# A change to a kernel

A Trainium2 kernel in Tile. Each change is traced through the code before it is run; then its result is given, and at the end why.

## The inputs

From the reference program:

~~~python
D_MODEL = 1024
BATCH = 1
SEQ = 1024
DEPTH = 2
MIX_WIDTH = D_MODEL
MLA_WIDTH = D_MODEL // 2
SGU_WIDTH = D_MODEL // 4
POOL_WIDTH = D_MODEL // 4
MLA_HEADS = 4
V_HEAD = MLA_WIDTH // MLA_HEADS
QK_NOPE = 64
QK_ROPE = 32
QK_HEAD = QK_NOPE + QK_ROPE
Q_LORA = D_MODEL // 4
KV_LORA = D_MODEL // 8
ROPE_THETA = 10000.0
Q_BLOCK = 128
SGU_HEADS = 4
SGU_HEAD_DIM = SGU_WIDTH // SGU_HEADS
CHUNK = 128
POOL_WINDOWS = (2, 4, 8, 16)
POOL_GROUPS = len(POOL_WINDOWS)
POOL_GROUP_DIM = POOL_WIDTH // POOL_GROUPS
IN_WIDTH = Q_LORA + KV_LORA + QK_ROPE + 2 * SGU_WIDTH + POOL_WIDTH
FFN_HIDDEN = -(-8 * D_MODEL // (3 * 256)) * 256
EPS = 1e-6
kernel_name = "hybrid_mla_sgu_pool_block"
_drawn_inputs = setup_inputs
def setup_inputs(seed: int = 0) -> dict:
    key = jax.random.key(seed)
    ks = jax.random.split(key, 24)
    f32 = jnp.float32
    def dense(k, shape, fan_in):
        return jax.random.normal(k, shape, f32) * fan_in ** -0.5
    def gain(k, shape):
        return 1.0 + 0.01 * jax.random.normal(k, shape, f32)
    x = jax.random.normal(ks[0], (BATCH, SEQ, D_MODEL), f32)
    start = jax.random.randint(ks[1], (BATCH, 1), 0, 4096, dtype=jnp.int32)
    positions = start + jnp.arange(SEQ, dtype=jnp.int32)[None, :]
    return {
        "x": x,
        "positions": positions,
        "g_mix_norm": gain(ks[2], (DEPTH, D_MODEL)),
        "w_in": dense(ks[3], (DEPTH, D_MODEL, IN_WIDTH), D_MODEL),
        "g_q_lat": gain(ks[4], (DEPTH, Q_LORA)),
        "w_q_up": dense(ks[5], (DEPTH, Q_LORA, MLA_HEADS * QK_HEAD), Q_LORA),
        "g_kv_lat": gain(ks[6], (DEPTH, KV_LORA)),
        "w_kv_up": dense(ks[7], (DEPTH, KV_LORA, MLA_HEADS * (QK_NOPE + V_HEAD)), KV_LORA),
        "g_q_head": gain(ks[8], (DEPTH, QK_HEAD)),
        "g_k_head": gain(ks[9], (DEPTH, QK_HEAD)),
        "g_sgu_v": gain(ks[10], (DEPTH, SGU_WIDTH)),
        "w_spatial": dense(ks[11], (DEPTH, SGU_HEADS, CHUNK, CHUNK), CHUNK),
        "b_spatial": 1.0 + 0.01 * jax.random.normal(ks[12], (DEPTH, SGU_HEADS, CHUNK), f32),
        "w_pool": dense(ks[13], (DEPTH, POOL_GROUPS, POOL_GROUP_DIM, POOL_GROUP_DIM), POOL_GROUP_DIM),
        "pool_scale": 1.0 + 0.1 * jax.random.normal(ks[14], (DEPTH, POOL_WIDTH), f32),
        "g_out_mla": gain(ks[15], (DEPTH, MLA_WIDTH)),
        "g_out_sgu": gain(ks[16], (DEPTH, SGU_WIDTH)),
        "g_out_pool": gain(ks[17], (DEPTH, POOL_WIDTH)),
        "w_out": dense(ks[18], (DEPTH, MIX_WIDTH, D_MODEL), MIX_WIDTH),
        "g_ffn_norm": gain(ks[19], (DEPTH, D_MODEL)),
        "w_gate": dense(ks[20], (DEPTH, D_MODEL, FFN_HIDDEN), D_MODEL),
        "w_up": dense(ks[21], (DEPTH, D_MODEL, FFN_HIDDEN), D_MODEL),
        "w_down": dense(ks[22], (DEPTH, FFN_HIDDEN, D_MODEL), FFN_HIDDEN),
    }
def setup_inputs(seed=0):
    import zlib
    import numpy as np
    out = dict(_drawn_inputs(seed))
    spreads = {}
    factors = {'g_mix_norm': 4.443,
     'g_q_lat': 8.0,
     'g_kv_lat': 5.007,
     'g_q_head': 8.0,
     'g_k_head': 8.0,
     'g_sgu_v': 52.609,
     'b_spatial': 40.169,
     'g_out_mla': 22.897,
     'g_out_sgu': 30.277,
     'g_out_pool': 31.849,
     'g_ffn_norm': 7.823}
    for name, (base, spread) in spreads.items():
        noise = np.random.default_rng([zlib.crc32(name.encode()), seed]).standard_normal(out[name].shape)
        drawn = base * np.exp(spread * noise) if base else spread * noise
        out[name] = __import__('jax').numpy.asarray(drawn.astype(out[name].dtype))
    for name, factor in factors.items():
        out[name] = (out[name] * factor).astype(out[name].dtype)
    return out
~~~

## The kernel

This version passes the check below.

~~~python
import math
from contextlib import ExitStack
import numpy as np
import concourse.bass as bass
import concourse.tile as tile
from concourse import mybir
from concourse._compat import with_exitstack
F32 = mybir.dt.float32
F32R = mybir.dt.float32r
I32 = mybir.dt.int32
AF = mybir.ActivationFunctionType
ALU = mybir.AluOpType
AX = mybir.AxisListType
PSUM = bass.MemoryType.PSUM
P = 128
L = 2
T = 1024
D = 1024
NK = D // P
TH = 512
NH = 4
QK = 96
NOPE = 64
ROPE = 32
VH = 128
FT = 22
GROUPS = [2, 4, 4, 4, 4, 4]
EPS = 1e-6
SCALE = 1.0 / math.sqrt(QK)
NEG = -3.0e38
C_MIX, C_FFN, C_OUT, C_LAT, C_Q, C_K, C_B, C_PS = 0, 8, 16, 24, 27, 28, 29, 33
NCOL = 35
def _pieces(n):
    from fractions import Fraction
    pi = Fraction(314159265358979323846264338327950288419716939937510582097494459230781640628620899, 10 ** 80)
    v = 1 / (2 * pi)
    out = []
    for _ in range(n):
        e = math.floor(math.log2(float(v)))
        q = Fraction(2) ** (e - 11)
        c = (v // q) * q
        out.append(float(c))
        v -= c
    return out
TURN = _pieces(5)
INV_FREQ = (1.0 / (np.float32(10000.0) ** (np.arange(16, dtype=np.float32) / np.float32(16)))).astype(np.float32)
MAGIC = 1.5 * 2.0 ** 23
@with_exitstack
def trunk_kernel(ctx, tc, xin, pos, cols, w1, w2, w3, wq, wkv, gsgu, grope, wsp, wpl, wo, wg, wu, wd2, wd4,
                 ident_in, keep_in, caus_in, invf_in, cnt_in, out):
    nc = tc.nc
    V, S, G, PE = nc.vector, nc.scalar, nc.gpsimd, nc.tensor
    def pool(name, bufs, **kw):
        return ctx.enter_context(tc.tile_pool(name=name, bufs=bufs, **kw))
    cst = pool("cst", 1)
    sb = pool("sb", 1)
    mmp = pool("mmp", 4, space=PSUM)
    sp = pool("sp", 2, space=PSUM)
    tp = pool("tp", 1, space=PSUM)
    op = pool("op", 1, space=PSUM)
    cnt = [0]
    def nm(s):
        cnt[0] += 1
        return f"{s}{cnt[0]}"
    def sbt(tag, shape, bufs, dt=F32):
        return sb.tile([P] + list(shape), dt, tag=tag, bufs=bufs, name=nm(tag))
    def big(shape=(2, 512), dt=F32):
        return sbt("xin", shape, 16, dt)
    def kvact(shape=(2, 512), dt=F32):
        return sbt("kv", shape, 10, dt)
    def two():
        return sbt("two", (512,), 3)
    def tmp3(shape):
        return sbt("tmp3", shape, 2)
    def small(n=8):
        return sbt("sm", (8,), 24)[:, :n]
    def mm():
        return mmp.tile([P, 512], F32, tag="mm", name=nm("mm"))
    def tb():
        return tp.tile([P, 512], F32, tag="t", name=nm("t"))
    def const(shape, src, name, dt=F32):
        t = cst.tile([P] + list(shape), dt, tag=name, name=name)
        nc.sync.dma_start(t, src)
        return t
    xt = {}
    for hf in range(2):
        for k in range(NK):
            xt[hf, k] = cst.tile([P, TH], F32, tag=f"x{hf}_{k}", name=f"x{hf}_{k}")
    col = []
    for l in range(L):
        col.append(const((NCOL,), cols[l], f"col{l}"))
    for k in range(NK):
        nc.sync.dma_start(xt[0, k], xin[k, 0])
        if k == 0:
            pass
    ident = const((P,), ident_in, "ident")
    for k in range(NK):
        nc.scalar.dma_start(xt[1, k], xin[k, 1])
    caus = const((P,), caus_in, "caus")
    keep = const((P,), keep_in, "keep")
    cntt = const((2, 16), cnt_in, "cntt")
    invf = const((16,), invf_in, "invf")
    post = const((8,), pos, "post", I32)
    half = cst.tile([P, 8], F32, tag="half", name="half")
    V.memset(half, -0.5)
    cosT = cst.tile([P, 8, 16], F32, tag="cosT", name="cosT")
    sinT = cst.tile([P, 8, 16], F32, tag="sinT", name="sinT")
    halo = cst.tile([P, 2, 16], F32, tag="halo", name="halo")
    def rsqrt(t, n):
        G.tensor_tensor(t, t, half[:, :n], op=ALU.pow)
    def split_w(dram, n):
        raw = sbt("wraw", (512,), 3)
        nc.sync.dma_start(raw[:, :n], dram)
        hl = sbt("whl", (2, 512), 4, F32R)
        S.copy(hl[:, 0, :n], raw[:, :n])
        V.tensor_tensor(hl[:, 1, :n], raw[:, :n], hl[:, 0, :n].bitcast(F32), op=ALU.subtract)
        return hl
    def split_scaled(hl, src, g):
        S.activation(hl[:, 0, :], src, AF.Copy, scale=g)
        V.scalar_tensor_tensor(hl[:, 1, :], src, g, hl[:, 0, :].bitcast(F32), op0=ALU.mult, op1=ALU.subtract)
    def mm3(ps, a, b, asl, bsl, first, last):
        PE.matmul(ps, lhsT=a[:, 0, asl], rhs=b[:, 0, bsl], start=first, stop=False)
        PE.matmul(ps, lhsT=a[:, 0, asl], rhs=b[:, 1, bsl], start=False, stop=False)
        PE.matmul(ps, lhsT=a[:, 1, asl], rhs=b[:, 0, bsl], start=False, stop=last)
    def sumsq(acc, src, first):
        if first:
            S.activation(acc, src, AF.Square)
        else:
            q = two()
            S.activation(q, src, AF.Square)
            V.tensor_add(acc, acc, q)
    def col_stats(acc, n):
        t = tb()
        for j in range(4):
            PE.transpose(t[:, j * P:(j + 1) * P], acc[:, j * P:(j + 1) * P], ident)
        r = small(4)
        V.reduce_sum(r, t.rearrange("p (j f) -> p j f", j=4), axis=AX.X)
        V.tensor_scalar(r, r, 1.0 / n, EPS, op0=ALU.mult, op1=ALU.add)
        rsqrt(r, 4)
        return r
    def row_bcast(r):
        t = tb()
        for j in range(4):
            PE.transpose(t[:, j * P:(j + 1) * P], r[:, j:j + 1].to_broadcast([P, P]), ident)
        o = sbt("rrow", (512,), 2)
        S.copy(o, t)
        return o
    def rope_tables():
        ang = two()[:, :128].rearrange("p (a b) -> p a b", a=8)
        pf = small(8)
        V.tensor_copy(pf, post)
        V.tensor_tensor(ang, pf.unsqueeze(2).to_broadcast([P, 8, 16]),
                        invf.unsqueeze(1).to_broadcast([P, 8, 16]), op=ALU.mult)
        ang = ang.rearrange("p a b -> p (a b)")
        ah = sbt("two", (512,), 3, F32R)
        V.tensor_copy(ah[:, :128], ang)
        ahf = ah[:, :128].bitcast(F32)
        V.tensor_tensor(ang, ang, ahf, op=ALU.subtract)
        pr = big((8, 128))
        rd = big((8, 128))
        tot = two()[:, :128]
        parts = [(ahf, c) for c in TURN[:4]] + [(ang, c) for c in TURN[:4]]
        for j, (a, c) in enumerate(parts):
            V.tensor_scalar(pr[:, j, :], a, c, None, op0=ALU.mult)
        def frac(p, r):
            V.tensor_scalar(r, p, MAGIC, None, op0=ALU.add)
            V.tensor_scalar(r, r, MAGIC, None, op0=ALU.subtract)
            V.tensor_tensor(p, p, r, op=ALU.subtract)
        frac(pr, rd)
        frac(pr, rd)
        V.reduce_sum(tot, pr.rearrange("p j f -> p f j"), axis=AX.X)
        for a, c in ((ahf, TURN[4]), (ang, TURN[4])):
            V.scalar_tensor_tensor(tot, a, c, tot, op0=ALU.mult, op1=ALU.add)
        r = rd[:, 0, :]
        frac(tot, r)
        S.activation(sinT.rearrange("p a b -> p (a b)"), tot, AF.Sin, scale=6.283185)
        V.tensor_scalar(tot, tot, 0.25, None, op0=ALU.add)
        frac(tot, r)
        S.activation(cosT.rearrange("p a b -> p (a b)"), tot, AF.Sin, scale=6.283185)
    def layer_consts(l):
        w = {}
        w["wq"] = const((2, 384), wq[l], "wq")
        w["wkv"] = const((768,), wkv[l], "wkv")
        w["gsgu"] = const((256,), gsgu[l], "gsgu")
        w["grope"] = const((2, 32), grope[l], "grope")
        w["wpl"] = const((2, 128), wpl[l], "wpl")
        w["wsp"] = const((4, 128), wsp[l], "wsp")
        V.tensor_tensor(w["wsp"], w["wsp"], keep.unsqueeze(1).to_broadcast([P, 4, P]), op=ALU.mult)
        return w
    def gcol(l, base, k, n=P):
        return col[l][:n, base + k:base + k + 1]
    def zin(l, hf, k):
        hl = sbt("zi", (2, 512), 2, F32R)
        split_scaled(hl, xt[hf, k], gcol(l, C_MIX, k))
        return hl
    def z1(l, hf):
        acc = sbt("acc", (512,), 3)
        ps = []
        for k in range(NK):
            sumsq(acc, xt[hf, k], k == 0)
            a = zin(l, hf, k)
            w = split_w(w1[l, k], 416)
            for t in range(4):
                if k == 0:
                    ps.append(mm())
                mm3(ps[t][:, :416], a, w, slice(t * P, (t + 1) * P), slice(0, 416), k == 0, k == NK - 1)
        r = col_stats(acc, D)
        lats = []
        ss = small(8)
        for t in range(4):
            lat = sbt("lat", (416,), 4)
            S.copy(lat, ps[t][:, :416])
            q = two()
            S.activation(q[:, :256], lat[:, :256], AF.Square, accum_out=ss[:, t:t + 1])
            S.activation(q[:, 256:384], lat[:, 256:384], AF.Square, accum_out=ss[:, 4 + t:5 + t])
            lats.append(lat)
        c = small(8)
        r2 = small(4)
        V.tensor_tensor(r2, r, r, op=ALU.mult)
        V.scalar_tensor_tensor(c[:, 0:4], ss[:, 0:4], 1.0 / 256, r2, op0=ALU.mult, op1=ALU.mult)
        V.scalar_tensor_tensor(c[:, 4:8], ss[:, 4:8], 1.0 / 128, r2, op0=ALU.mult, op1=ALU.mult)
        V.tensor_scalar(c, c, EPS, None, op0=ALU.add)
        rsqrt(c, 8)
        V.tensor_tensor(c[:, 0:4], c[:, 0:4], r, op=ALU.mult)
        V.tensor_tensor(c[:, 4:8], c[:, 4:8], r, op=ALU.mult)
        return lats, r, c
    def mla_proj(l, hf, w, lats, r, c, kts, vts, qts):
        for t in range(4):
            lat = lats[t]
            qk = big((8, 96))
            V.tensor_scalar(qk[:, 4:8, 64:96], lat[:, 384:416].unsqueeze(1).to_broadcast([P, 4, 32]),
                            r[:, t:t + 1], None, op0=ALU.mult)
            S.activation(lat[:, 0:256], lat[:, 0:256], AF.Copy, scale=c[:, t:t + 1])
            S.activation(lat[:, 256:384], lat[:, 256:384], AF.Copy, scale=c[:, 4 + t:5 + t])
            tps = tb()
            for j in range(3):
                PE.transpose(tps[:, j * P:(j + 1) * P], lat[:, j * P:(j + 1) * P], ident)
            lt = tmp3((3, 128))
            V.tensor_tensor(lt, tps[:, :384].rearrange("p (a b) -> p a b", a=3),
                            col[l][:, C_LAT:C_LAT + 3].unsqueeze(2).to_broadcast([P, 3, P]), op=ALU.mult)
            pq = mm()
            PE.matmul(pq[:, :384], lhsT=lt[:, 0, :], rhs=w["wq"][:, 0, :], start=True, stop=False)
            PE.matmul(pq[:, :384], lhsT=lt[:, 1, :], rhs=w["wq"][:, 1, :], start=False, stop=True)
            S.copy(qk[:, 0:4, :].rearrange("p a b -> p (a b)"), pq[:, :384])
            pk = mm()
            PE.matmul(pk[:, :256], lhsT=lt[:, 2, :], rhs=w["wkv"][:, 0:256], start=True, stop=True)
            V.tensor_copy(qk[:, 4:8, 0:64], pk[:, :256].rearrange("p (a b) -> p a b", a=4))
            pv = mm()
            PE.matmul(pv, lhsT=lt[:, 2, :], rhs=w["wkv"][:, 256:768], start=True, stop=True)
            pair = hf * 2 + t // 2
            if t % 2 == 0:
                vts[pair] = kvact()
                kts[pair] = kvact((4, 256))
                qts[pair] = kvact((4, 256)) if hf == 0 else big((4, 256))
            S.copy(vts[pair][:, t % 2, :], pv)
            sq = tmp3((8, 96))
            S.activation(sq, qk, AF.Square)
            rs = small(8)
            V.reduce_sum(rs, sq, axis=AX.X)
            V.tensor_scalar(rs, rs, 1.0 / QK, EPS, op0=ALU.mult, op1=ALU.add)
            rsqrt(rs, 8)
            V.tensor_tensor(qk, qk, rs.unsqueeze(2).to_broadcast([P, 8, QK]), op=ALU.mult)
            xr = qk[:, :, 64:96]
            V.tensor_tensor(qk[:, 0:4, 64:96], qk[:, 0:4, 64:96],
                            w["grope"][:, 0:1, :].to_broadcast([P, 4, 32]), op=ALU.mult)
            V.tensor_tensor(qk[:, 4:8, 64:96], qk[:, 4:8, 64:96],
                            w["grope"][:, 1:2, :].to_broadcast([P, 4, 32]), op=ALU.mult)
            tt = hf * 4 + t
            rt = tmp3((3, 8, 32))
            cb = cosT[:, tt:tt + 1, :].to_broadcast([P, 8, 16])
            sb_ = sinT[:, tt:tt + 1, :].to_broadcast([P, 8, 16])
            V.tensor_tensor(rt[:, 0, :, 0:16], xr[:, :, 0:16], cb, op=ALU.mult)
            V.tensor_tensor(rt[:, 0, :, 16:32], xr[:, :, 16:32], cb, op=ALU.mult)
            V.tensor_tensor(rt[:, 1, :, 0:16], xr[:, :, 16:32], sb_, op=ALU.mult)
            V.tensor_tensor(rt[:, 1, :, 16:32], xr[:, :, 0:16], sb_, op=ALU.mult)
            V.tensor_tensor(xr[:, :, 0:16], rt[:, 0, :, 0:16], rt[:, 1, :, 0:16], op=ALU.subtract)
            V.tensor_tensor(xr[:, :, 16:32], rt[:, 0, :, 16:32], rt[:, 1, :, 16:32], op=ALU.add)
            for j, (dst, cc) in enumerate(((qts[pair], C_Q), (kts[pair], C_K))):
                tq = tb()
                for h in range(4):
                    PE.transpose(tq[:QK, h * P:(h + 1) * P], qk[:, 4 * j + h, :], ident)
                S.activation(dst[:QK, :, (t % 2) * P:(t % 2 + 1) * P],
                             tq[:QK].rearrange("p (a b) -> p a b", a=4), AF.Copy, scale=gcol(l, cc, 0, QK))
    def z2(l, hf):
        ps = []
        for k in range(NK):
            a = zin(l, hf, k)
            w = split_w(w2[l, k], 512)
            for t in range(4):
                if k == 0:
                    ps.append(mm())
                mm3(ps[t], a, w, slice(t * P, (t + 1) * P), slice(0, 512), k == 0, k == NK - 1)
        uvs = []
        for pr in range(2):
            uv = big((2, 512))
            for j in range(2):
                S.copy(uv[:, j, :], ps[2 * pr + j])
            uvs.append(uv)
        return uvs
    def sgu(l, hf, w, uvs, r, mix):
        ss = small(4)
        for t in range(4):
            q = two()
            S.activation(q[:, :256], uvs[t // 2][:, t % 2, 256:512], AF.Square, accum_out=ss[:, t:t + 1])
        c = small(4)
        V.tensor_tensor(c, r, r, op=ALU.mult)
        V.scalar_tensor_tensor(c, ss, 1.0 / 256, c, op0=ALU.mult, op1=ALU.mult)
        V.tensor_scalar(c, c, EPS, None, op0=ALU.add)
        rsqrt(c, 4)
        V.tensor_tensor(c, c, r, op=ALU.mult)
        sg = small(4)
        for pr in range(2):
            uv = uvs[pr]
            for j in range(2):
                t = 2 * pr + j
                V.scalar_tensor_tensor(uv[:, j, 256:512], uv[:, j, 256:512], c[:, t:t + 1], w["gsgu"],
                                       op0=ALU.mult, op1=ALU.mult)
            pz = mm()
            for h in range(4):
                PE.matmul(pz[:, h * P:(h + 1) * P], lhsT=w["wsp"][:, h, :],
                          rhs=uv[:, :, 256 + h * 64:256 + (h + 1) * 64], start=True, stop=True)
            zc = two()
            V.tensor_tensor(zc.rearrange("p (h x) -> p h x", h=4), pz.rearrange("p (h x) -> p h x", h=4),
                            col[l][:, C_B:C_B + 4].unsqueeze(2).to_broadcast([P, 4, P]), op=ALU.add)
            zv = zc.rearrange("p (h c x) -> p h c x", h=4, c=2)
            for j in range(2):
                t = 2 * pr + j
                u = uv[:, j, 0:256].rearrange("p (h x) -> p h x", h=4)
                V.scalar_tensor_tensor(u, zv[:, :, j, :], r[:, t:t + 1], u, op0=ALU.mult, op1=ALU.mult)
                S.activation(uv[:, j, 256:512], uv[:, j, 0:256], AF.Square, accum_out=sg[:, t:t + 1])
        V.tensor_scalar(sg, sg, 1.0 / 256, EPS, op0=ALU.mult, op1=ALU.add)
        rsqrt(sg, 4)
        for t in range(4):
            u = uvs[t // 2][:, t % 2, 0:256]
            V.tensor_scalar(u, u, sg[:, t:t + 1], None, op0=ALU.mult)
        for f in range(2):
            tps = tb()
            for t in range(4):
                PE.transpose(tps[:, t * P:(t + 1) * P], uvs[t // 2][:, t % 2, f * P:(f + 1) * P], ident)
            mix[4 + f] = big((2, 512), F32R)
            split_scaled(mix[4 + f], tps, gcol(l, C_OUT, 4 + f))
    def z3(l, hf, r):
        ps = [mm(), mm()]
        for k in range(NK):
            a = zin(l, hf, k)
            w = split_w(w3[l, k], 256)
            for f in range(2):
                mm3(ps[f], w, a, slice(f * P, (f + 1) * P), slice(0, 512), k == 0, k == NK - 1)
        rr = row_bcast(r)
        pins = []
        for f in range(2):
            pin = sbt("pin", (528,), 2)
            if hf == 0:
                V.memset(pin[:, 0:16], 0.0)
            else:
                V.tensor_copy(pin[:, 0:16], halo[:, f, :])
            V.tensor_tensor(pin[:, 16:528], ps[f], rr, op=ALU.mult)
            if hf == 0:
                V.tensor_copy(halo[:, f, :], pin[:, 512:528])
            pins.append(pin)
        return pins
    def pool_mix(l, hf, w, pins, mix):
        acc = sbt("acc", (512,), 3)
        for f in range(2):
            pin = pins[f]
            sums = tmp3((528,))
            more = tmp3((528,))
            V.tensor_add(sums[:, 1:528], pin[:, 1:528], pin[:, 0:527])
            if f == 0:
                V.tensor_add(more[64:128, 3:528], sums[64:128, 3:528], sums[64:128, 1:526])
            else:
                V.tensor_add(more[:, 3:528], sums[:, 3:528], sums[:, 1:526])
                V.tensor_add(sums[:, 7:528], more[:, 7:528], more[:, 3:524])
                V.tensor_add(more[64:128, 15:528], sums[64:128, 15:528], sums[64:128, 7:520])
            wins = ((2, 4), (8, 16))[f]
            o = 16
            if hf == 0:
                for src, lo in ((sums, 0), (more, 64)):
                    s16 = src[lo:lo + 64, 16:32]
                    V.tensor_tensor(s16, s16, cntt[lo:lo + 64, f, :], op=ALU.mult)
                    V.tensor_tensor(pin[lo:lo + 64, 16:32], s16, pin[lo:lo + 64, 16:32], op=ALU.subtract)
                o = 32
            for src, lo, win in ((sums, 0, wins[0]), (more, 64, wins[1])):
                V.scalar_tensor_tensor(pin[lo:lo + 64, o:528], src[lo:lo + 64, o:528], 1.0 / win,
                                       pin[lo:lo + 64, o:528], op0=ALU.mult, op1=ALU.subtract)
            py = mm()
            PE.matmul(py, lhsT=w["wpl"][:, f, :], rhs=pin[:, 16:528], start=True, stop=True)
            S.activation(pin[:, 16:528], py, AF.Copy, scale=gcol(l, C_PS, f))
            sumsq(acc, pin[:, 16:528], f == 0)
        rc = col_stats(acc, 256)
        rr = row_bcast(rc)
        for f in range(2):
            y = pins[f][:, 16:528]
            V.tensor_tensor(y, y, rr, op=ALU.mult)
            mix[6 + f] = big((2, 512), F32R)
            split_scaled(mix[6 + f], y, gcol(l, C_OUT, 6 + f))
    def attention(l, hf, kts, vts, qts, mix):
        acc = sbt("acc", (512,), 3)
        for h in range(4):
            po = op.tile([P, 512], F32, tag="o", name=nm("o"))
            for ii in range(4):
                i = hf * 4 + ii
                nk = (i + 1) * P
                nch = (nk + 511) // 512
                qT = qts[i // 2][:QK, h, (i % 2) * P:(i % 2 + 1) * P]
                nmx = small(2)
                ps = []
                for c in range(nch):
                    s = sp.tile([P, 512], F32, tag="s", name=nm("s"))
                    w = min(512, nk - c * 512)
                    for o in range(0, w, 256):
                        n = min(256, w - o)
                        PE.matmul(s[:, o:o + n], lhsT=qT, rhs=kts[(c * 512 + o) // 256][:QK, h, :n],
                                  start=True, stop=True)
                    if c == nch - 1:
                        V.tensor_tensor(s[:, w - P:w], s[:, w - P:w], caus, op=ALU.add)
                    V.tensor_reduce(nmx[:, c:c + 1], s[:, :w], axis=AX.X, op=ALU.max, negate=True)
                    ps.append((s, w))
                b = small(1)
                if nch == 2:
                    V.tensor_scalar(b, nmx[:, 0:1], nmx[:, 1:2], SCALE, op0=ALU.min, op1=ALU.mult)
                else:
                    V.tensor_scalar(b, nmx[:, 0:1], SCALE, None, op0=ALU.mult)
                p = big((1024,))
                sm = small(2)
                for c, (s, w) in enumerate(ps):
                    S.activation(p[:, c * 512:c * 512 + w], s[:, :w], AF.Exp, bias=b, scale=SCALE,
                                 accum_out=sm[:, c:c + 1])
                if nch == 2:
                    V.tensor_tensor(sm[:, 0:1], sm[:, 0:1], sm[:, 1:2], op=ALU.add)
                V.reciprocal(sm[:, 0:1], sm[:, 0:1])
                V.tensor_scalar(p[:, :nk], p[:, :nk], sm[:, 0:1], None, op0=ALU.mult)
                for j0 in range(0, i + 1, 4):
                    nj = min(4, i + 1 - j0)
                    tps = tb()
                    for j in range(nj):
                        PE.transpose(tps[:, j * P:(j + 1) * P], p[:, (j0 + j) * P:(j0 + j + 1) * P], ident)
                    pt = sbt("pt", (512,), 2)
                    if j0 == 0:
                        S.copy(pt[:, :nj * P], tps[:, :nj * P])
                    else:
                        V.tensor_copy(pt[:, :nj * P], tps[:, :nj * P])
                    for j in range(nj):
                        jj = j0 + j
                        PE.matmul(po[:, ii * P:(ii + 1) * P], lhsT=vts[jj // 2][:, jj % 2, h * P:(h + 1) * P],
                                  rhs=pt[:, j * P:(j + 1) * P], start=jj == 0, stop=jj == i)
            o = two()
            S.copy(o, po)
            sumsq(acc, o, h == 0)
            mix[h] = big((2, 512), F32R)
            split_scaled(mix[h], o, gcol(l, C_OUT, h))
        return row_bcast(col_stats(acc, 512))
    def out_half(l, hf, part, mix, rr=None, acc=None):
        k0 = 0 if part else 4
        for d in range(NK):
            w = split_w(wo[l, d, part], 512)
            ps = mm()
            for k in range(4):
                mm3(ps, w, mix[k0 + k], slice(k * P, (k + 1) * P), slice(0, 512), k == 0, k == 3)
            x = xt[hf, d]
            if rr is None:
                V.tensor_add(x, x, ps)
            else:
                q = two()
                V.tensor_tensor(q, ps, rr, op=ALU.mult)
                V.tensor_add(x, x, q)
                sumsq(acc, x, d == 0)
    def norm2(l, hf, acc):
        rr = row_bcast(col_stats(acc, D))
        xn = []
        for k in range(NK):
            q = two()
            V.scalar_tensor_tensor(q, xt[hf, k], gcol(l, C_FFN, k), rr, op0=ALU.mult, op1=ALU.mult)
            hl = big((2, 512), F32R)
            S.copy(hl[:, 0, :], q)
            V.tensor_tensor(hl[:, 1, :], q, hl[:, 0, :].bitcast(F32), op=ALU.subtract)
            xn.append(hl)
        return xn
    def ffn(l, xns):
        f0 = 0
        full = slice(0, 512)
        for g, ng in enumerate(GROUPS):
            lastg = g == len(GROUPS) - 1
            acts = {}
            for f in range(f0, f0 + ng):
                sl = []
                for mat in range(2):
                    dram = (wg, wu)[mat]
                    ws = [split_w(dram[l, f, kh], 512) for kh in range(2)]
                    for hf in range(2):
                        ps = mm()
                        for k in range(NK):
                            mm3(ps, ws[k // 4], xns[hf][k], slice((k % 4) * P, (k % 4 + 1) * P), full,
                                k == 0, k == NK - 1)
                        if mat == 0:
                            a = sbt("sl", (512,), 3)
                            S.activation(a, ps, AF.Silu)
                            sl.append(a)
                        else:
                            a = sl[hf]
                            V.tensor_tensor(a, ps, a, op=ALU.mult)
                            hl = kvact((2, 512), F32R)
                            S.copy(hl[:, 0, :], a)
                            V.tensor_tensor(hl[:, 1, :], a, hl[:, 0, :].bitcast(F32), op=ALU.subtract)
                            acts[hf, f - f0] = hl
            for hfs in (((0,), (1,)) if lastg else ((0, 1),)):
                for d in range(NK):
                    src = wd2[l, d] if g == 0 else wd4[l, g - 1, d]
                    w = split_w(src, ng * P)
                    for hf in hfs:
                        ps = mm()
                        for j in range(ng):
                            mm3(ps, w, acts[hf, j], slice(j * P, (j + 1) * P), full, j == 0, j == ng - 1)
                        V.tensor_add(xt[hf, d], xt[hf, d], ps)
                        if lastg and l == L - 1:
                            nc.sync.dma_start(out[d, hf], xt[hf, d])
            f0 += ng
    for l in range(L):
        w = layer_consts(l)
        kts, vts, qts = {}, {}, {}
        xns = []
        for hf in range(2):
            mix = {}
            lats, r, c = z1(l, hf)
            if l == 0 and hf == 0:
                rope_tables()
            mla_proj(l, hf, w, lats, r, c, kts, vts, qts)
            uvs = z2(l, hf)
            sgu(l, hf, w, uvs, r, mix)
            pins = z3(l, hf, r)
            pool_mix(l, hf, w, pins, mix)
            out_half(l, hf, 0, mix)
            rr = attention(l, hf, kts, vts, qts, mix)
            acc = sbt("acc", (512,), 3)
            out_half(l, hf, 1, mix, rr, acc)
            xns.append(norm2(l, hf, acc))
        ffn(l, xns)
_ORDER = ["x", "pos", "cols", "w1", "w2", "w3", "wq", "wkv", "gsgu", "grope", "wsp", "wpl", "wo", "wg", "wu",
          "wd2", "wd4", "ident", "keep", "caus", "invf", "cnt"]
def _layout(i):
    f = np.float32
    a = {k: np.asarray(v) for k, v in i.items()}
    o = {}
    o["x"] = a["x"][0].T.reshape(NK, P, 2, TH).transpose(0, 2, 1, 3)
    o["pos"] = a["positions"][0].reshape(8, P).T
    cols = np.zeros((L, P, NCOL), f)
    cols[:, :, C_MIX:C_MIX + 8] = a["g_mix_norm"].reshape(L, 8, P).transpose(0, 2, 1)
    cols[:, :, C_FFN:C_FFN + 8] = a["g_ffn_norm"].reshape(L, 8, P).transpose(0, 2, 1)
    gout = np.concatenate([a["g_out_mla"], a["g_out_sgu"], a["g_out_pool"]], 1)
    cols[:, :, C_OUT:C_OUT + 8] = gout.reshape(L, 8, P).transpose(0, 2, 1)
    cols[:, :, C_LAT:C_LAT + 2] = a["g_q_lat"].reshape(L, 2, P).transpose(0, 2, 1)
    cols[:, :, C_LAT + 2] = a["g_kv_lat"]
    cols[:, :, C_Q:C_Q + 2] = 1.0
    cols[:, :NOPE, C_Q] = a["g_q_head"][:, :NOPE]
    cols[:, :NOPE, C_K] = a["g_k_head"][:, :NOPE]
    cols[:, :, C_B:C_B + 4] = a["b_spatial"].transpose(0, 2, 1)
    cols[:, :, C_PS:C_PS + 2] = a["pool_scale"].reshape(L, 2, P).transpose(0, 2, 1)
    o["cols"] = cols
    wi = a["w_in"].reshape(L, NK, P, -1)
    o["w1"] = wi[..., 0:416]
    o["w2"] = wi[..., 416:928]
    o["w3"] = wi[..., 928:1184]
    o["wq"] = a["w_q_up"].reshape(L, 2, P, 384).transpose(0, 2, 1, 3)
    kv = a["w_kv_up"].reshape(L, P, NH, NOPE + VH)
    o["wkv"] = np.concatenate([kv[..., :NOPE].reshape(L, P, 256), kv[..., NOPE:].reshape(L, P, 512)], 2)
    o["gsgu"] = np.broadcast_to(a["g_sgu_v"][:, None, :], (L, P, 256))
    gr = np.stack([a["g_q_head"][:, NOPE:], a["g_k_head"][:, NOPE:]], 1)
    o["grope"] = np.broadcast_to(gr[:, None], (L, P, 2, ROPE))
    o["wsp"] = a["w_spatial"].transpose(0, 3, 1, 2)
    wpl = np.zeros((L, P, 2, P), f)
    for g in range(4):
        s = (g % 2) * 64
        wpl[:, s:s + 64, g // 2, s:s + 64] = a["w_pool"][:, g]
    o["wpl"] = wpl
    wo = a["w_out"].reshape(L, 2, 4, P, NK, P).transpose(0, 4, 1, 3, 2, 5)[:, :, ::-1]
    o["wo"] = wo.reshape(L, NK, 2, P, 512)
    for n, s in (("wg", "w_gate"), ("wu", "w_up")):
        o[n] = a[s].reshape(L, 2, 4, P, FT, P).transpose(0, 4, 1, 3, 2, 5).reshape(L, FT, 2, P, 512)
    wd = a["w_down"].reshape(L, FT, P, NK, P)
    o["wd2"] = wd[:, :2].transpose(0, 3, 2, 1, 4).reshape(L, NK, P, 256)
    o["wd4"] = wd[:, 2:].reshape(L, 5, 4, P, NK, P).transpose(0, 1, 4, 3, 2, 5).reshape(L, 5, NK, P, 512)
    o["ident"] = np.eye(P, dtype=f)
    s, t = np.arange(P)[:, None], np.arange(P)[None, :]
    o["keep"] = (t >= s).astype(f)
    o["caus"] = np.where(t > s, f(NEG), f(0)).astype(f)
    o["invf"] = np.broadcast_to(INV_FREQ, (P, 16))
    t1 = np.arange(1, 17, dtype=f)
    cnt = np.zeros((P, 2, 16), f)
    for g, win in enumerate((2, 4, 8, 16)):
        cnt[(g % 2) * 64:(g % 2) * 64 + 64, g // 2, :] = f(1) / np.minimum(t1, f(win))
    o["cnt"] = cnt
    return [np.ascontiguousarray(o[k]) for k in _ORDER]
def kernel(**inputs):
    import concourse.bacc as bacc
    from concourse.bass_utils import run_bass_kernel_spmd
    nc = bacc.Bacc("TRN2", target_bir_lowering=False, num_devices=1, dynamic_dma_scratch_size=1024)
    arrays, args = {}, []
    for name, a in zip(_ORDER, _layout(inputs)):
        arrays[f"in_{name}_dram"] = a
        args.append(nc.dram_tensor(f"in_{name}_dram", a.shape, mybir.dt.from_np(a.dtype), kind="ExternalInput").ap())
    args.append(nc.dram_tensor("out_dram", (NK, 2, P, TH), F32, kind="ExternalOutput").ap())
    with tile.TileContext(nc) as tc:
        trunk_kernel(tc, *args)
    r = run_bass_kernel_spmd(nc, [arrays], core_ids=[0])
    o = r.results[0]["out_dram"]
    return np.ascontiguousarray(o.transpose(0, 2, 1, 3).reshape(D, T).T[None])
~~~

## The check

Each version is built for the chip and then run in the instruction-level simulator with its race detector on. The run must end, and the outputs must be finite and agree with the reference within bounds. A version can fail by a data race, a semaphore race, a deadlock, NaN or inf, wrong values, a read of memory that it has not written, or a refusal by the build. The simulator fills memory that was never written with NaN and refuses most reads of bytes that still belong to an earlier tile. Tile gives a tile its slot at its first write; tiles of one tag take their slots in the order in which the code first writes them, while other ready work may be reordered; a deadlock over slots is found when the kernel is built. The race detector takes semaphore waits and drains, with what follows from them, as order. Queue order serves between TensorE's matmuls and transposes, except in the row-tile case below; on another engine it does not order a compute instruction's write after an earlier compute instruction's read, whatever the distance. It also counts as data races, when nothing orders them, two engines on one PSUM bank and 32-partition quadrant, reads included; two matmuls from different row tiles of one tiling mode into one bank and quadrant; and two Pool instructions in which different Q7 cores both read or both write the same 16 partitions, the cores being counted from each operand's start partition. A wait on an engine's compute instruction covers its earlier compute instructions. Most reads of SBUF or PSUM bytes last written under another tensor's name are refused, padding included.

## Change 1, to the kernel above

~~~diff
--- before.py
+++ after.py
@@ -108,12 +108,12 @@
     halo = cst.tile([P, 2, 16], F32, tag="halo", name="halo")
     def rsqrt(t, n):
         G.tensor_tensor(t, t, half[:, :n], op=ALU.pow)
-    def split_w(dram, n):
+    def split_w(dram, n, eng=None):
         raw = sbt("wraw", (512,), 3)
         nc.sync.dma_start(raw[:, :n], dram)
         hl = sbt("whl", (2, 512), 4, F32R)
         S.copy(hl[:, 0, :n], raw[:, :n])
-        V.tensor_tensor(hl[:, 1, :n], raw[:, :n], hl[:, 0, :n].bitcast(F32), op=ALU.subtract)
+        (eng or G).tensor_tensor(hl[:, 1, :n], raw[:, :n], hl[:, 0, :n].bitcast(F32), op=ALU.subtract)
         return hl
     def split_scaled(hl, src, g):
         S.activation(hl[:, 0, :], src, AF.Copy, scale=g)
@@ -128,7 +128,7 @@
         else:
             q = two()
             S.activation(q, src, AF.Square)
-            V.tensor_add(acc, acc, q)
+            G.tensor_tensor(acc, acc, q, op=ALU.add)
     def col_stats(acc, n):
         t = tb()
         for j in range(4):
@@ -519,21 +519,30 @@
         w = layer_consts(l)
         kts, vts, qts = {}, {}, {}
         xns = []
-        for hf in range(2):
-            mix = {}
-            lats, r, c = z1(l, hf)
-            if l == 0 and hf == 0:
-                rope_tables()
-            mla_proj(l, hf, w, lats, r, c, kts, vts, qts)
-            uvs = z2(l, hf)
-            sgu(l, hf, w, uvs, r, mix)
-            pins = z3(l, hf, r)
-            pool_mix(l, hf, w, pins, mix)
-            out_half(l, hf, 0, mix)
-            rr = attention(l, hf, kts, vts, qts, mix)
-            acc = sbt("acc", (512,), 3)
-            out_half(l, hf, 1, mix, rr, acc)
-            xns.append(norm2(l, hf, acc))
+        mix = ({}, {})
+        la, ra, ca = z1(l, 0)
+        if l == 0:
+            rope_tables()
+        mla_proj(l, 0, w, la, ra, ca, kts, vts, qts)
+        lb, rb, cb = z1(l, 1)
+        uva = z2(l, 0)
+        mla_proj(l, 1, w, lb, rb, cb, kts, vts, qts)
+        rra = attention(l, 0, kts, vts, qts, mix[0])
+        sgu(l, 0, w, uva, ra, mix[0])
+        pina = z3(l, 0, ra)
+        pool_mix(l, 0, w, pina, mix[0])
+        uvb = z2(l, 1)
+        rrb = attention(l, 1, kts, vts, qts, mix[1])
+        out_half(l, 0, 0, mix[0])
+        sgu(l, 1, w, uvb, rb, mix[1])
+        pinb = z3(l, 1, rb)
+        pool_mix(l, 1, w, pinb, mix[1])
+        acca = sbt("acc", (512,), 3)
+        out_half(l, 0, 1, mix[0], rra, acca)
+        out_half(l, 1, 0, mix[1])
+        accb = sbt("acc", (512,), 3)
+        out_half(l, 1, 1, mix[1], rrb, accb)
+        xns = [norm2(l, 0, acca), norm2(l, 1, accb)]
         ffn(l, xns)
 _ORDER = ["x", "pos", "cols", "w1", "w2", "w3", "wq", "wkv", "gsgu", "grope", "wsp", "wpl", "wo", "wg", "wu",
           "wd2", "wd4", "ident", "keep", "caus", "invf", "cnt"]
~~~

### Trace

1. The diff, hunk by hunk.
   - `split_w` gains `eng=None`. Its subtract moves from Vector to `G`, with tags `wraw` (3) and `whl` (4), output F32R.
   - `sumsq` moves its add from Vector to `G`, on tags `acc` (3) and `two` (3).
   - The per-half loop is replaced by an interleaved order over both halves. Each tile that spans phases now lives longer: `xin` (16), `kv` (10), `lat` (4), `sm` (24), `acc` (3), `pin` (2), `rrow` (2), and PSUM tags `mm` (4), `t` (1), `s` (2), `o` (1).

2. `split_w` on Pool. The line `(eng or G).tensor_tensor(hl[:, 1, :n], raw[:, :n], hl[:, 0, :n].bitcast(F32), op=ALU.subtract)` has all three operands in SBUF, so the Trainium skill's PSUM rule (the page "PSUM — Partial Sum Buffer": GpSimd cannot touch PSUM) is not met. `raw` comes from the DMA and `hl[:, 0]` from `S.copy`, both under their own names before the read. Every operand starts at partition 0 and spans 128, so each Q7 core reads and writes its own 16 partitions. The matmul reader waits through Tile. No caller passes `eng`. The step closes.

3. `sumsq` on Pool. `G.tensor_tensor(acc, acc, q, op=ALU.add)` has `acc` and `q` in SBUF in every caller: z1, pool_mix, attention and out_half. The source `src` may lie elsewhere, but only ScalarE reads it. For k=0, `S.activation(acc, ...)` writes `acc` first. For k=1 through 7, Pool reads and writes it in place on the same cores. The step closes.

4. New names and data order. `mix = ({}, {})` is indexed as `mix[0]`, `mix[1]`. `rope_tables()` still precedes the first `mla_proj`. Attention on half 0 reads `kts` pairs 0 and 1, written by `mla_proj(l, 0, ...)`; half 1 reads pairs 0 to 3, all written. `halo` is written by `z3(l, 0, ra)` and read by `z3(l, 1, rb)`, in that order. `xt[0, d]` is first altered by `out_half(l, 0, 0, mix[0])`, after z1, z2 and z3 of half 0. The data closes.

5. Tag `xin`, 16 slots. Does the longer life overflow it?
   - z2(0): uva, 2 live. mla_proj(1): two `qts` pairs make 4, plus a transient `qk`.
   - attention(0): four mix tiles, 8. sgu(0): mix 4 and 5 make 10, then uva goes, 8. pool_mix(0): 10.
   - z2(1): uvb, 12. attention(1): at h=3 there are 15, `p` takes the 16th, and after the last `p` is released `mix[1][3]` makes 16. The two `qts` then go, 14.
   - out_half(0,0) frees four, 10. sgu(1) adds 2 for 12, then uvb goes, 10. pool_mix(1): 12.
   - Both norms: 16.
   The peak is exactly 16, and each wait is met by work earlier in the code. The tag closes.

6. Tag `kv`, 10 slots. mla_proj(0) takes 6 and mla_proj(1) takes 4, all before attention(0), total 10. Attention(1) is their last reader, and ffn comes later with at most 8 per group. The tag closes.

7. Tags `lat`, `acc`, `pin`, `sm`. The `lat` tiles of z1(1) wait for mla_proj(0), earlier in the code. The `acc` tiles of z1, attention and pool_mix each end at their own `col_stats`; only `acca` and `accb` are left, 2 of 3. `pina` ends in pool_mix(0) before `pinb`. In `sm`, few tiles span phases (ra, ca, rb, cb) out of 24. All close.

8. Tag `rrow`, allocated by `o = sbt("rrow", (512,), 2)` in `row_bcast`. First writes in code order for layer 0 are:
   - rra, at the end of attention(0). Its readers are `V.tensor_tensor(q, ps, rr, op=ALU.mult)` inside `out_half(l, 0, 1, mix[0], rra, acca)`.
   - rr of z3(0), read by the two `pin` products and released.
   - rr of pool_mix(0), read by the two `y` products and released.
   - rrb, at the end of attention(1), read inside `out_half(l, 1, 1, mix[1], rrb, accb)`.
   - rr of z3(1), from `rr = row_bcast(r)`.
   When the fifth is to be written, rra holds one slot and rrb the other. Both readers stand later in the code than `pinb = z3(l, 1, rb)`. In the old order, a half's attention result was consumed before the next half's z3, so at most one lived across a phase.

9. Can the scheduler escape by running out_half(0,1) early? Its inputs (mix[0][0..3], rra, weights) are ready long before. However, its `ps = mm()` tiles share tag `mm`, and tiles of a tag are first written in code order. Between z3(1) and out_half(0,1) stand the `py = mm()` tiles of pool_mix(1). The first `py` is written by `PE.matmul(py, lhsT=w["wpl"][:, f, :], rhs=pin[:, 16:528], ...)`, and `pin` comes from `V.tensor_tensor(pin[:, 16:528], ps[f], rr, op=ALU.mult)`, which needs the blocked rr. So out_half(0,1) cannot make its first PSUM write before rr exists.

10. The cycle, written out: S.copy into rr of z3(1) waits for an `rrow` slot; the slot waits for rra's last reader at d=7 of out_half(0,1); that reader waits for its `mm` tile; that tile follows `py` of pool_mix(1); `py` waits for `pin`; `pin` waits for rr. Releasing rrb instead is no way out, since out_half(1,1) comes after out_half(0,1) on the same tag. `whl` order and tag `t` (one buffer, whose tile would be held by the blocked `S.copy(o, t)`) give no relief either.

11. Remaining places. The `mm` tag elsewhere: z1(1) holds four, released by `S.copy(lat, ...)`, then z2(0) takes four, released by its `uv` copies. Attention uses `s`, `o` and `t`, each released inside the head loop or, for the last two `t` tiles, in `col_stats` and `row_bcast` right after it. There is no further cycle. SBUF size does not grow, since tags, shapes and bufs are unchanged.

12. Weighing. The two moves to Pool are legal on the printed lines, and no stale or unwritten read was found. The `rrow` tag needs three live tiles with two slots, in layer 0, with no dependence on timing. It is met while slots are assigned, before any simulation, so the forecast is a slot deadlock found by the build at the `rr` of `z3(l, 1, rb)`.

Verdict before the run: it deadlocks (chance of passing: 3 in 100).

### Result

The version deadlocked.

~~~text
DeadlockException: Deadlock detected!
Tile wpl_8121 (needed by I-8122, InstDMACopy from kernel.py::83) is waiting for a slot of tag 'wpl' (without tag= or offset=, a tile's tag is its name) of pool 'cst' (bufs=1); all of that tag's slots are held by wpl_134.
Tile pin1826_9708 (needed by I-9709, InstMemset from kernel.py::354) is waiting for a slot of tag 'pin' of pool 'sb' (bufs=2); all of that tag's slots are held by pin703_2980, pin704_2983.
Tile rrow702_2978 (needed by I-2979, InstTensorCopy from kernel.py::146) is waiting for a slot of tag 'rrow' of pool 'sb' (bufs=2); all of that tag's slots are held by rrow366_1570, rrow635_2641.
Tile whl740_3132 (needed by I-3133, InstTensorCopy from kernel.py::115) is waiting for a slot of tag 'whl' of pool 'sb' (bufs=4); all of that tag's slots are held by whl721_3038, whl725_3060, whl730_3084, whl735_3108.
Tile wraw754_3202 (needed by I-3203, InstDMACopy from kernel.py::113) is waiting for a slot of tag 'wraw' of pool 'sb' (bufs=3); all of that tag's slots are held by wraw739_3130, wraw744_3154, wraw749_3178.
If the tiles on a line above must be live at the same time, raise bufs= for their tag or give some of them another tag.
  line 611, in kernel: with tile.TileContext(nc) as tc:
~~~

## Trying a fix

Steps 8 to 10 found this fault: rrow702 is the `rr` of `z3(l, 1, rb)`, and its holders rrow366 and rrow635 are `rra` and `rrb`. A repair has to end `rra` before that `z3`; a third 2 KiB slot would leave SBUF no room.

~~~diff
--- before.py
+++ after.py
@@ -535,9 +535,9 @@
         rrb = attention(l, 1, kts, vts, qts, mix[1])
         out_half(l, 0, 0, mix[0])
+        acca = sbt("acc", (512,), 3)
+        out_half(l, 0, 1, mix[0], rra, acca)
         sgu(l, 1, w, uvb, rb, mix[1])
         pinb = z3(l, 1, rb)
         pool_mix(l, 1, w, pinb, mix[1])
-        acca = sbt("acc", (512,), 3)
-        out_half(l, 0, 1, mix[0], rra, acca)
         out_half(l, 1, 0, mix[1])
         accb = sbt("acc", (512,), 3)
~~~

`rra` now ends before `z3(l, 1, rb)`, so `rrow` never needs more than two tiles. `acca` lives across `pool_mix(l, 1, ...)`, which makes two of three `acc` slots. `xin` still peaks at 16 in attention(1), then drops to 6 before `sgu(l, 1, ...)`. No tag grows. Half 0 of `xt` has no other reader in between, so values stand. The Pool subtract into F32R, not yet simulated, is the remaining risk. Chance of passing: 85 in 100.

The patched version passed the check.

The run confirms that ending `rra` before `z3(l, 1, rb)` cures the fault under the check, and that both Pool moves pass there; the patched version was not run on a chip. It gives up only the late place of `out_half(l, 0, 1, ...)` and keeps the rest of the interleaving. The words "has to" above are too strong: by the count of live tiles a third `rrow` slot would be another cure, if a tag such as `sl` yields 2 KiB. Otherwise there is no room, since the printed shapes and `bufs` already take more than 222 of the 224 KiB of a partition.

## Why change 1 failed

The deciding rule comes from the stated check: tiles of one tag are first written in the order in which the code writes them. A reader that stands later in the code can therefore be held by another tag, even when its own inputs are ready. Before the change, the loop consumed attention's row in `out_half(l, hf, 1, mix, rr, acc)` before the next half's `z3`, which protected the same two-slot line.

On a chip. The build stops while the instructions are being ordered, so no program exists and nothing reaches a chip.

The trace in hindsight. The forecast was right and for the right cause. Steps 8 to 10 decided it. Step 6 has one false statement: "Attention(1) is their last reader" holds for eight of the ten `kv` tiles; the two `qts` tiles of half 0 are last read in attention(0). Its count of 6 plus 4 is right. Step 5 recounts to a peak of 16, met by `p` at h=3, but its next count is false: the two `qts` of half 1 are last read by score matmuls before the last `p` is written, so `mix[1][3]` makes 14, not 16. Step 1 overstates the longer lives: the `pin` tiles and the PSUM tiles are still read out in the same or the next phase, as before the change. The patched version settles for the check the open doubts on the Pool subtract and Pool add (steps 2 and 3). It leaves the `xin` and `kv` slot counts as they are; for `xin` it frees four tiles of half 0 earlier, so the run tests that tag in the new order.

To carry over. When phases of two halves are interleaved, list for each tag every tile whose last reader now lies after a later tile's first write, and compare the live count with `bufs`. Then ask whether that reader could run early, or is itself held by the code order of another tag, as `mm` held it here. Where no space is left for another slot, move the reader up in the code.
